# A change to a kernel

A Trainium2 kernel in raw Bass. Each change is traced through the code before it is run; then its result is given, and at the end why.

## The inputs

From the reference program:

~~~python
D_MODEL = 1024
BATCH = 1
SEQ = 512
DEPTH = 1
HEAD_DIM = 64
MOBA_HEADS = D_MODEL // (2 * HEAD_DIM)
DIFF_HEADS = D_MODEL // (4 * HEAD_DIM)
MOBA_WIDTH = MOBA_HEADS * HEAD_DIM
DIFF_QK_WIDTH = DIFF_HEADS * 2 * HEAD_DIM
DIFF_V_DIM = 2 * HEAD_DIM
DIFF_WIDTH = DIFF_HEADS * DIFF_V_DIM
MIX_WIDTH = MOBA_WIDTH + DIFF_WIDTH
IN_PROJ_WIDTH = 3 * MOBA_WIDTH + 2 * DIFF_QK_WIDTH + DIFF_WIDTH
MOBA_BLOCK = 256
MOBA_TOPK = 3
MOBA_QCHUNK = 32
DENSE_QBLOCK = 128
FFN_HIDDEN = ((8 * D_MODEL + 3 * 256 - 1) // (3 * 256)) * 256
ROPE_THETA = 10000.0
RMS_EPS = 1e-6
kernel_name = "hymba_moba_diffattn_swiglu"
_drawn_inputs = setup_inputs
def setup_inputs(seed: int = 0) -> dict:
    key = jax.random.key(seed)
    ks = jax.random.split(key, 17)
    f32 = jnp.float32
    def nrm(k, shape, scale):
        return jax.random.normal(k, shape, f32) * scale
    def gain(k, shape):
        return 1.0 + 0.02 * jax.random.normal(k, shape, f32)
    L = DEPTH
    return {
        "x": jax.random.normal(ks[0], (BATCH, SEQ, D_MODEL), f32),
        "attn_norm": gain(ks[1], (L, D_MODEL)),
        "w_in": nrm(ks[2], (L, D_MODEL, IN_PROJ_WIDTH), D_MODEL ** -0.5),
        "moba_q_norm": gain(ks[3], (L, HEAD_DIM)),
        "moba_k_norm": gain(ks[4], (L, HEAD_DIM)),
        "diff_q_norm": gain(ks[5], (L, HEAD_DIM)),
        "diff_k_norm": gain(ks[6], (L, HEAD_DIM)),
        "lambda_q1": nrm(ks[7], (L, HEAD_DIM), 0.1),
        "lambda_k1": nrm(ks[8], (L, HEAD_DIM), 0.1),
        "lambda_q2": nrm(ks[9], (L, HEAD_DIM), 0.1),
        "lambda_k2": nrm(ks[10], (L, HEAD_DIM), 0.1),
        "diff_subln": gain(ks[11], (L, DIFF_V_DIM)),
        "w_out": nrm(ks[12], (L, MIX_WIDTH, D_MODEL), MIX_WIDTH ** -0.5),
        "ffn_norm": gain(ks[13], (L, D_MODEL)),
        "w_gate": nrm(ks[14], (L, D_MODEL, FFN_HIDDEN), D_MODEL ** -0.5),
        "w_up": nrm(ks[15], (L, D_MODEL, FFN_HIDDEN), D_MODEL ** -0.5),
        "w_down": nrm(ks[16], (L, FFN_HIDDEN, D_MODEL), FFN_HIDDEN ** -0.5),
    }
def setup_inputs(seed=0):
    import zlib
    import numpy as np
    out = dict(_drawn_inputs(seed))
    spreads = {}
    factors = {'attn_norm': 2.757,
     'moba_q_norm': 8.0,
     'moba_k_norm': 8.0,
     'diff_q_norm': 4.857,
     'diff_k_norm': 4.754,
     'lambda_k1': 2.926,
     'lambda_q2': 7.528,
     'lambda_k2': 8.0,
     'diff_subln': 4.741,
     'ffn_norm': 4.152}
    for name, (base, spread) in spreads.items():
        noise = np.random.default_rng([zlib.crc32(name.encode()), seed]).standard_normal(out[name].shape)
        drawn = base * np.exp(spread * noise) if base else spread * noise
        out[name] = __import__('jax').numpy.asarray(drawn.astype(out[name].dtype))
    for name, factor in factors.items():
        out[name] = (out[name] * factor).astype(out[name].dtype)
    return out
~~~

## The kernel

This version passes the check below. Parts that the changes do not touch are left out, as marked.

~~~python
from contextlib import ExitStack
import concourse.bass as bass
from concourse import mybir
ALU = mybir.AluOpType
ACT = mybir.ActivationFunctionType
AX = mybir.AxisListType
F32 = mybir.dt.float32
F32R = mybir.dt.float32r
U32 = mybir.dt.uint32
P = 128
SEQ = 512
D = 1024
# ... lines 13 to 16 left out
TT = SEQ // P
KT = D // P
PAIRS = 8
MOBA_PAIRS = 4
FT = FFN // P
LAMBDA_INIT = 0.8 - 0.6 * 1.0
Q_GAIN, K_GAIN = KT, KT + PAIRS
RSQRT_OPS = 9
# ... lines 25 to 33 stand in the diff
G_OUT = 3 * PAIRS
G_FFN = G_OUT + KT
G_DOWN = G_FFN + 2 * FT
TILES = G_DOWN + FT
UNITS = FT // 2
HALF = SEQ // 2
KTH = KT // 2
SLOTS = 4
# ... lines 42 to 54 left out
PLACE = {q: n for n, q in enumerate(ORDER)}
PRODUCTS = len(ORDER)
AGAIN = SLOTS
FIRST = ((4, 0, 0), (4, 1, 1), (5, 0, 2), (5, 1, 3), (2, 0, 0), (2, 1, 1), (3, 0, 2), (3, 1, 3))
SUM_ORDER = [(u, n) for u in range(1, UNITS) for n in (1, 2, 3, 4)]
SUM_AT = {s: n + 1 for n, s in enumerate(SUM_ORDER)}
# ... lines 61 to 65 left out
HOMES = {("B11", c): c for c in range(CHUNKS)} | {("B21", c): 6 + c for c in range(CHUNKS)} | {
    ("B22", c): (12, 13, 6, 7, 8, 9)[c] for c in range(CHUNKS)}
SUM_HALF = UNITS // 2 + 1
def step_at(q, c):
    return DOWN.index(q) * CHUNKS + c
def chunk_pairs(c):
# ... lines 72 to 78 stand in the diff
            n = 4
            for s in shape[1:]:
                n *= s
            if at is None:
                at = cursor[0]
                cursor[0] += n
            return nc.alloc_sbuf_tensor_at(name, shape, dt, offset=at), at
        def sem(name):
            return ctx.enter_context(nc.semaphore(name))
        X, _ = place("residual", [P, TT, D], F32)
        RAW, _ = place("w_raw", [P, 4, D], F32)
        WH, at_wh = place("w_hi", [P, 4, D], F32R)
        WL, at_wl = place("w_lo", [P, 4, D], F32R)
        ident, _ = place("ident", [P, P], F32)
        mask, _ = place("mask", [P, P], F32)
        cosT, at_cos = place("cos", [P, SEQ], F32)
        sinT, _ = place("sin", [P, SEQ], F32)
        small, _ = place("small", [P, 256], F32)
        QG, at_tmp = place("q_gained", [P, SEQ], F32)
        QR, _ = place("q_rotated", [P, SEQ], F32)
        QS, _ = place("q_roped", [P, SEQ], F32)
        KG, _ = place("k_gained", [P, SEQ], F32)
# ... lines 101 to 106 stand in the diff
        G0, _ = place("gate_first", [P, SEQ], F32, at_tmp + 3 * 2048)
        T1, _ = place("w_sum_1", [P, D], F32, at_tmp + 4 * 2048)
        U1, _ = place("up_second", [P, SEQ], F32, at_tmp + 6 * 2048)
        WO, _ = place("w_out_parts", [P, 2, D], F32R, at_tmp)
        KB = 1024
        SHIFT = 320
        H1, r0 = place("h_parts", [P, KT, 2, SEQ], F32R)
        MIX, r1 = place("mixed_parts", [P, KT, 2, SEQ], F32R)
        SC, _ = place("h2_sum_parts", [P, 5, 2, KTH, HALF], F32R, r0 + SHIFT)
        LATE = [place(f"down_raw_{n}", [P, D], F32, r0 + (4 * n if n < 5 else 34) * KB)[0] for n in range(6)]
        SN, _ = place("hidden_sums", [P, UNITS, HALF], F32, r0 + 22 * KB)
        RAW1, _ = place("w_raw_odd", [P, 4, D], F32, r0 + 40 * KB + SHIFT)
        G1, _ = place("gate_second", [P, SEQ], F32, r0 + 56 * KB + SHIFT)
        U0, _ = place("up_first", [P, SEQ], F32, r0 + 58 * KB + SHIFT)
        V2B, _ = place("q16_kept_1", [P, SEQ], F32, r0 + 60 * KB + SHIFT)
        HID, _ = place("hidden", [P, FT, SEQ], F32, r0 + 62 * KB + SHIFT)
        A1, _ = place("h2_first_parts", [P, 2, KT, HALF], F32R, r0 + 106 * KB + SHIFT)
        AR, _ = place("hidden_parts", [P, SLOTS, 2, SEQ], F32R, r0 + 106 * KB + 512)
        T2, _ = place("w_sum_2", [P, D], F32, at_cos)
        V2 = (V2A, V2B)
        r2 = r1 + 32 * KB
        VF, _ = place("v_turned", [P, TT, P], F32, r2)
        QF, _ = place("q_ready", [P, SEQ], F32, r2 + 8 * KB)
        KF, _ = place("k_ready", [P, SEQ], F32, r2 + 10 * KB)
        SQQ, _ = place("q_squared", [P, SEQ], F32, r2 + 16 * KB)
        SQK, _ = place("k_squared", [P, SEQ], F32, r2 + 18 * KB)
        MSR, _ = place("mean_square_rows", [P, SEQ], F32, r2 + 2 * KB)
        KBC, _ = place("k_rstd_spread", [P, TT, 2, HEAD], F32, r2 + 20 * KB)
        ON, _ = place("o_normed", [P, TT, P], F32, r2 + 22 * KB)
        LAM0, _ = place("lambda_in", [P, 4 * HEAD], F32, r2 + 22 * KB)
        HN2, _ = place("h2_normed", [P, TT, D], F32, r2)
        JUNK2, _ = place("squares2", [P, D], F32, r2 + 16 * KB)
        G2, _ = place("ffn_gain", [P, D], F32, r2 + 20 * KB)
        r3 = r2 + 24 * KB
        H2R, _ = place("h2_by_dim", [P, KT, SEQ], F32, r3)
# ... lines 142 to 152 stand in the diff
        RQ = small[:, 96:104]
        SUM = small[:, 104:112]
        RS = small[:, 112:120]
        MX = small[:, 120:128]
        NB = small[:, 128:136]
        SS = small[:, 136:140]
        SO = small[:, 140:144]
        LP = small[:, 144:148]
        MLAM = small[:, 148:149]
        SUBG = small[:, 149:150]
        NL = small[:, 152:156]
        S2 = small[:, 156:160]
        EX = small[:, 160:176]
        EO = small[:, 176:180]
        XR = small[:, 180:184]
# ... lines 168 to 174 stand in the diff
        raw_in = [sem(f"raw_in{s}") for s in range(4)]
        raw1_in = [sem(f"raw_odd_in{s}") for s in range(4)]
        sums_w = sem("w_sums_ready")
        c_hi = sem("product_hi_ready")
        c_lo = sem("product_lo_ready")
# ... lines 180 to 190 left out
        w_hi = sem("w_hi_ready")
        w_lo = sem("w_lo_ready")
# ... lines 193 to 195 left out
        x_newton = sem("x_newton_step")
        qk_newton = sem("qk_newton_step")
        o_newton = sem("o_newton_step")
        h2_newton = sem("h2_newton_step")
        ex_ready = sem("eps_scaled")
# ... lines 201 to 207 stand in the diff
        lam_exp = sem("lambda_exps")
        lam_step = sem("lambda_step")
        lam_s = sem("lambda_ready")
        q_ev = sem("q_evacuated")
        k_ev = sem("k_evacuated")
# ... lines 213 to 247 left out
        tb_added = [sem(f"down_sum_added{c}") for c in range(CHUNKS)]
        t3_added = [sem(f"down_raw_added{c}") for c in range(CHUNKS)]
        s1_s, s2_s_, s3_s, s4_s = (sem(f"hidden_sum_{n}") for n in (1, 2, 3, 4))
        x11a_s, x12a_s, x22a_s = sem("p1_added"), sem("p16_taken"), sem("p5_added")
        x21a_s = sem("p167_added")
# ... lines 253 to 258 stand in the diff
            if moba:
                return t * 8 + (2 * qt + a + 1)
            return t * 4 + (4 * MOBA_PAIRS + qt + 1)
        def turned_at(qt, moba):
            return 3 * P if moba and qt == 0 else 0
        def maps(moba):
            return range(2) if moba else range(1)
        def unit_raw(u, role):
            return (RAW, RAW1)[u % 2][:, ROLES.index(role)]
        def unit_raw_wait(engine, u, role):
# ... lines 269 to 271 left out
            else:
                engine.wait_ge(raw_in[n], 16 * (LOADS_BEFORE[n] + u // 2 + 1))
# ... lines 274 to 320 left out
        def _(sp):
            def load(g, slot, back):
                if back:
                    sp.wait_ge(w_lo, g - (back - 1))
                sp.dma_start(RAW[:, slot], wt[g]).then_inc(raw_in[slot], 16)
            def rotate(dst, src, evac, pool, done, p):
                sp.wait_ge(evac, p * 2 + 2)
                if from_(p, 1):
# ... lines 329 to 340 stand in the diff
            sp.dma_start(LAM0[:], lams).then_inc(misc_in, 16)
            def pair_loads(p):
                load(p * 3 + 3, 0, 3)
                rotate(QR, QG, q_ev, q_step, q_rot, p)
                load(p * 3 + 4, 1, 3)
                rotate(KR, KG, k_ev, k_step, k_rot, p)
                load(p * 3 + 5, 2, 3)
            pair_loads(0)
            with sp.Fori(1, PAIRS) as p:
                pair_loads(p)
            load(RING3, 3, 0)
            for g in range(RING3 + 1, G_FFN):
                load(g, g % 4, 4)
            def unit_load(u, role):
                n = ROLES.index(role)
                if u == 0:
                    sp.wait_ge(w_lo, G_FFN - 3 + n)
                elif u == 1:
                    sp.wait_ge(wo_s, 2 * TT)
                else:
                    last = {"B11": "Q1", "B21": "Q4", "B12": "Q7", "B22": "Q3"}[role] if u > 2 else role
                    sp.wait_ge(c_lo, PLACE[last, u - 2] + 1)
                    if role == "B11" and u > 2:
                        sp.wait_ge(sums_w, SUM_AT[u - 2, 1])
                g = G_FFN + 4 * u + (role in ("B12", "B22"))
                k = (role in ("B21", "B22")) * KTH * P
                sp.dma_start(unit_raw(u, role).rearrange("p (f n) -> p f n", f=2),
                             wt[g:g + 3:2, :, k:k + KTH * P].rearrange("f p n -> p f n")).then_inc(
                                 (raw_in, raw1_in)[u % 2][n], 16)
            def down_load(role, c):
                home = HOMES[role, c]
                if tenant(home, role) == 2:
                    sp.wait_ge(c_lo, PRODUCTS + step_at("P2", home - 6) + 1)
                elif home < 8:
                    u = UNITS - 2 + home // 4
                    last = ("Q1", "Q4", "Q7", "Q3")[home % 4]
                    sp.wait_ge(c_lo, PLACE[last, u] + 1)
                    if home % 4 == 0:
                        sp.wait_ge(sums_w, SUM_AT[u, 1])
                else:
                    sp.wait_ge(c_used, done(PRODUCTS - 1))
                sp.dma_start(down_raw(role, c).rearrange("p (f n) -> p f n", n=SEQ),
                             down_rows(role, c)).then_inc(down_raw_sem(role, c), 16)
            for u in range(UNITS):
                for role in ROLES:
                    unit_load(u, role)
                if u == 0:
                    sp.wait_ge(o_turn, PAIRS - MOBA_PAIRS)
                    sp.dma_start(G2[:], gain2).then_inc(gain2_in, 16)
# ... lines 390 to 392 left out
            for n, (tt, half, added) in enumerate(((0, 0, 1), (1, 0, 1), (0, 1, 2), (1, 1, 2), (2, 1, 3), (3, 1, 3),
                                                   (2, 0, 4), (3, 0, 5))):
                sp.wait_ge(y_add, added)
                sp.dma_start(out[tt, :, half * SEQ:(half + 1) * SEQ],
                             X[:, tt, half * SEQ:(half + 1) * SEQ]).then_inc(stored, 16)
            sp.wait_ge(stored, 16 * 2 * TT)
# ... lines 399 to 415 left out
        def _(act):
            def split_hi(slot, loads):
                act.wait_ge(raw_in[slot], loads * 16)
                nc.scalar.activation(WH[:, slot], RAW[:, slot], ACT.Copy).then_inc(w_hi, 1)
            def project_hi(p, j):
                if from_(p, 1) or j >= 3:
                    act.wait_ge(w_used, p * 3 + (j - 2))
                split_hi(j % 3, p + (j // 3 + 1))
            def out_hi(g):
                if g == RING3:
                    act.wait_ge(raw_in[3], 16)
                    act.wait_ge(q_step, 3 * PAIRS)
                    act.wait_ge(k_step, 3 * PAIRS)
                    nc.scalar.activation(WO[:, 0], RAW[:, 3], ACT.Copy).then_inc(w_hi, 1)
                else:
                    k = 2 * (g - RING3 - 1)
                    act.wait_ge(raw_in[g % 4], 16 * LOADS_BEFORE[g % 4])
                    act.wait_ge(w_used, G_OUT)
                    nc.scalar.activation(H1[:, k:k + 2, 0], RAW[:, g % 4].rearrange("p (k n) -> p k n", k=2),
                                         ACT.Copy).then_inc(w_hi, 1)
            def product_hi(n):
# ... lines 437 to 447 left out
                nc.scalar.activation(WH[:, n % SLOTS], product_source(n), ACT.Copy).then_inc(c_hi, 1)
            def evacuate(p, j, bank, SQ, G, ev, col, evs, o_used):
# ... lines 450 to 457 left out
                nc.scalar.activation(G[:], ps[:, bank], ACT.Copy, scale=VEC[:, bass.ds(p + col, 1)]).then_inc(ev, 1)
            def q_evac(p, o_used):
                evacuate(p, 0, 0, SQQ, QG, q_ev, Q_GAIN, q_step, o_used)
            def k_evac(p, o_used):
                evacuate(p, 1, 1, SQK, KG, k_ev, K_GAIN, k_step, o_used)
            def v_evac(p):
# ... lines 464 to 466 left out
                nc.scalar.activation(VT[:], ps[:, 0], ACT.Copy).then_inc(v_ev, 1)
            def mean_square_copy(p):
                act.wait_ge(msr_s, p + 1)
                if from_(p, 1):
                    act.wait_ge(ms_s, p)
                rows = HEAD + 2
                nc.scalar.activation(MSR[0:rows], ps[0:rows, 7], ACT.Copy).then_inc(msr_ev, 1)
            def exps(t, v, moba):
                act.wait_ge(nb_s, t * NV + (v + 1))
                for qt in VISITS[v]:
                    W = (qt + 1) * P
# ... lines 478 to 488 left out
            def pt_copy(t, qt, moba):
                for a in maps(moba):
# ... lines 491 to 494 left out
                    nc.scalar.activation(PT[:, a, 0:qt + 1, qt * P:(qt + 1) * P],
                                         ps[:, bank, at:at + (qt + 1) * P].rearrange("p (k q) -> p k q", q=P),
                                         ACT.Copy).then_inc(pt_ev, 1)
            def o_squares(t):
                act.wait_ge(pv_s, t + 1)
                act.wait_ge(ms_s, min(t + 2, PAIRS) if isinstance(t, int) else t + 2)
                for qt in range(TT):
                    qs = slice(qt * P, (qt + 1) * P)
                    ins = nc.scalar.activation(SQQ[:, qs], ps[:, 6, qs], ACT.Square, accum_out=SO[:, qt:qt + 1])
                ins.then_inc(o_sq, 1)
            def mix_hi(t, moba):
                if moba:
                    act.wait_ge(pv_s, t + 1)
                    nc.scalar.activation(MIX[:, t, 0], ps[:, 6], ACT.Copy).then_inc(mh_s, 1)
                else:
                    act.wait_ge(o_turn, t - (MOBA_PAIRS - 1))
                    nc.scalar.activation(MIX[:, t, 0], ps[:, 6], ACT.Copy, scale=SUBG).then_inc(mh_s, 1)
            def x_squares(t, before):
                act.wait_ge(x_in[t], 16)
                if before:
# ... lines 515 to 537 stand in the diff
            exps(0, 0, True)
            exps(0, 1, True)
            pt_copy(0, 0, True)
            pt_copy(0, 1, True)
            q_evac(1, False)
            project_hi(1, 3)
            pt_copy(0, 2, True)
            exps(0, 2, True)
            k_evac(1, False)
            pt_copy(0, 3, True)
            project_hi(1, 4)
            mean_square_copy(1)
            v_evac(1)
            mix_hi(0, True)
            with act.Fori(1, MOBA_PAIRS) as t:
                project_hi(t + 1, 2)
# ... lines 554 to 616 left out
            def h2_raw(tt):
                act.wait_ge(h2_turned, tt + 1)
                nc.scalar.activation(H2R[:, :, tt * P:(tt + 1) * P],
                                     ps[:, 0:2].rearrange("p b (k q) -> p (b k) q", q=P),
                                     ACT.Copy).then_inc(h2r_s, 1)
            def first_hi(tt):
                act.wait_ge(h2r_s, tt + 1)
                qs = slice(tt * P, (tt + 1) * P)
                nc.scalar.activation(A1[:, 0, :, qs], H2R[:, :, qs], ACT.Copy).then_inc(a1_hi, 1)
            def second_hi(tt):
                act.wait_ge(h2r_s, tt + 1)
                qs, qr = slice((tt - 2) * P, (tt - 1) * P), slice(tt * P, (tt + 1) * P)
                nc.scalar.activation(SC[:, 3:5, 0, :, qs], H2R[:, :, qr].rearrange("p (b k) q -> p b k q", b=2),
                                     ACT.Copy).then_inc(a2_hi, 1)
            def sum_hi(i, source, ready, n):
                act.wait_ge(ready, n)
                nc.scalar.activation(SC[:, i, 0], source, ACT.Copy).then_inc(sc_hi, 1)
            def keep_q1(u):
# ... lines 635 to 637 left out
                nc.scalar.activation(C1[:], ps[:, bank("Q1", u)], ACT.Copy).then_inc(c1_s, 1)
# ... lines 639 to 734 left out
        def _(dve):
# ... lines 736 to 768 left out
            def project_lo(p, j):
                split_lo(j % 3, p * 3 + (j + 1))
# ... lines 771 to 778 left out
            def product_lo(n):
                dve.wait_ge(c_hi, n + 1)
                nc.vector.tensor_tensor(WL[:, n % SLOTS], product_source(n), WH[:, n % SLOTS].bitcast(F32),
                                        ALU.subtract).then_inc(c_lo, 1)
            def scales(p):
                dve.wait_ge(ms_s, p + 1)
                if not from_(p, 1):
                    dve.wait_ge(ex_ready, 1)
                means = ps[:, 7].rearrange("p (s c) -> p s c", c=HEAD)[:, :, 0:2]
                y = rsqrt(means, 16, 1.0, qk_newton, p, EX)
                if from_(p, 1):
                    dve.wait_ge(kb_s, p)
                y = y.rearrange("p (t j a) -> p t j a", t=TT, j=2)
                nc.vector.tensor_copy(KBC[:], y[:, :, 1].unsqueeze(3).broadcast_to([P, TT, 2, HEAD])).then_inc(kbc_s, 1)
                if from_(p, 1):
                    dve.wait_ge(ex_s, p * 8)
                nc.vector.tensor_scalar(RQ.rearrange("p (t a) -> p t a", a=2), y[:, :, 0], HEAD ** -0.5, None,
                                        ALU.mult).then_inc(rq_s, 1)
            def rope_cos(p, G, S, ev, step):
                dve.wait_ge(ev, p * 2 + 2)
                nc.vector.tensor_tensor(S[:], G[:], cosT[:], ALU.mult).then_inc(step, 1)
            def rope_sin(p, R, S, ready, rot, step):
                dve.wait_ge(rot, p * 64 + 64)
                nc.vector.tensor_tensor(R[:], R[:], sinT[:], ALU.mult).then_inc(step, 1)
                dve.wait_ge(step, p * 3 + 2)
                nc.vector.tensor_tensor(ready[:], S[:], R[:], ALU.add).then_inc(step, 1)
            def q_rope(p):
                if from_(p, 1):
                    dve.wait_ge(sc_s, p * NV)
                rope_cos(p, QG, QS, q_ev, q_step)
                rope_sin(p, QR, QS, QF, q_rot, q_step)
            def k_rope_cos(p):
                rope_cos(p, KG, KS, k_ev, k_step)
            def k_rope_sin(p):
                rope_sin(p, KR, KS, KS, k_rot, k_step)
            def v_scale(t):
# ... lines 815 to 819 left out
                nc.vector.tensor_tensor(VF[:], ps[:, 7].rearrange("p (t d) -> p t d", t=TT),
                                        XR.unsqueeze(2).broadcast_to([P, TT, P]), ALU.mult).then_inc(vf_s, 1)
            def k_norm(p):
                dve.wait_ge(kb_s, p + 1)
                dve.wait_ge(k_step, p * 3 + 3)
                if from_(p, 1):
                    dve.wait_ge(sc_s, p * NV)
                nc.vector.tensor_tensor(KF[:], KS[:], ps[:, 7], ALU.mult).then_inc(kn_s, 1)
            def maxima(t, v):
                n = t * NV + (v + 1)
                first, blocks = VISITS[v][0], len(VISITS[v])
# ... lines 831 to 838 left out
                for qt in VISITS[v]:
                    s0 = score_at(qt)
                    ins = nc.vector.tensor_reduce(MX[:, 2 * qt:2 * qt + 2], ps[:, 2:4, s0:s0 + (qt + 1) * P], AX.X,
                                                  ALU.max)
                ins.then_inc(mx_s, 1)
                dve.wait_ge(mx_s, n)
                dve.wait_ge(rq_s, t + 1)
                nc.vector.scalar_tensor_tensor(out=NB[:, i], in0=MX[:, i], scalar=-1.0, in1=RQ[:, i], op0=ALU.mult,
                                               op1=ALU.mult).then_inc(nb_s, 1)
            def norm(t, v, moba):
                first, blocks = VISITS[v][0], len(VISITS[v])
                i, last = 2 * first, 2 * (first + blocks)
                dve.wait_ge(ex_s, t * 8 + last)
                nc.vector.reciprocal(RS[:, i:last], SUM[:, i:last]).then_inc(rs_s, 1)
                dve.wait_ge(rs_s, t * NV + (v + 1))
                if not moba:
                    nc.vector.scalar_tensor_tensor(out=NL[:, first:first + blocks], in0=SUM[:, i:last:2], scalar=MLAM,
                                                   in1=RS[:, i + 1:last:2], op0=ALU.mult,
                                                   op1=ALU.mult).then_inc(lr_s, 1)
                    dve.wait_ge(lr_s, t * NV + (v + 1 - NV * MOBA_PAIRS))
                for qt in VISITS[v]:
                    W = (qt + 1) * P
                    p0, p1 = PR[qt % 2][:, 0, 0:W], PR[qt % 2][:, 1, 0:W]
                    if moba:
                        nc.vector.tensor_scalar(p0, p0, RS[:, 2 * qt:2 * qt + 1], None, ALU.mult).then_inc(pn_s, 1)
                        nc.vector.tensor_scalar(p1, p1, RS[:, 2 * qt + 1:2 * qt + 2], None,
                                                ALU.mult).then_inc(pn_s, 1)
# ... lines 866 to 868 left out
                if not moba and v == NV - 1:
                    sums = SUM.rearrange("p (t a) -> p t a", a=2)[:, :, 0]
                    nc.vector.scalar_tensor_tensor(out=EO, in0=sums, scalar=EPS, in1=sums, op0=ALU.mult,
                                                   op1=ALU.mult).then_inc(eo_s, 1)
            def o_norm(t):
# ... lines 874 to 876 left out
                nc.vector.tensor_tensor(ON[:], ps[:, 6].rearrange("p (t d) -> p t d", t=TT), y.unsqueeze(2).broadcast_to([P, TT, P]),
                                        ALU.mult).then_inc(on_s, 1)
            def mix_lo(t, moba):
                dve.wait_ge(mh_s, t + 1)
                if moba:
                    nc.vector.tensor_tensor(MIX[:, t, 1], ps[:, 6], MIX[:, t, 0].bitcast(F32),
                                            ALU.subtract).then_inc(ml_s, 1)
                else:
# ... lines 885 to 902 stand in the diff
            nc.vector.tensor_scalar(EX.rearrange("p (t c) -> p t c", t=TT),
# ... lines 904 to 909 stand in the diff
                                             LAM0[:, 2 * j * HEAD:(2 * j + 1) * HEAD],
                                             LAM0[:, (2 * j + 1) * HEAD:(2 * j + 2) * HEAD], ALU.mult),
                     lam_step, j + 1)
                nc.vector.tensor_reduce(LP[:, j:j + 1], LAM0[:, 2 * j * HEAD:(2 * j + 1) * HEAD], AX.X,
                                        ALU.add).then_inc(lam_dot, 1)
            nc.vector.tensor_scalar(SUBG, VEC[:, 24:25], 1.0 - LAMBDA_INIT, None, ALU.mult)
# ... lines 916 to 928 stand in the diff
            project_lo(1, 2)
            v_scale(0)
            norm(0, 0, True)
            maxima(0, 1)
            norm(0, 1, True)
            maxima(0, 2)
            project_lo(1, 3)
            norm(0, 2, True)
            q_rope(1)
            k_rope_cos(1)
            project_lo(1, 4)
            scales(1)
            k_rope_sin(1)
            k_norm(1)
# ... lines 943 to 1010 left out
            def add_residual(half, tt):
                dve.wait_ge(wo_s, TT * half + tt + 1)
                at = (slice(None), tt, slice(half * SEQ, (half + 1) * SEQ))
                nc.vector.tensor_tensor(X[at], ps[:, OUT_BANKS[half][tt]], X[at], ALU.add).then_inc(res, 1)
            def first_lo(tt):
                dve.wait_ge(a1_hi, tt + 1)
                qs = slice(tt * P, (tt + 1) * P)
                nc.vector.tensor_tensor(A1[:, 1, :, qs], H2R[:, :, qs], A1[:, 0, :, qs].bitcast(F32),
                                        ALU.subtract).then_inc(a1_lo, 1)
            def second_lo(tt):
                dve.wait_ge(a2_hi, tt - 1)
                qs, qr = slice((tt - 2) * P, (tt - 1) * P), slice(tt * P, (tt + 1) * P)
                nc.vector.tensor_tensor(SC[:, 3:5, 1, :, qs], H2R[:, :, qr].rearrange("p (b k) q -> p b k q", b=2),
                                        SC[:, 3:5, 0, :, qs].bitcast(F32), ALU.subtract).then_inc(a2_lo, 1)
            def sums(tt):
                dve.wait_ge(h2r_s, tt + 1)
                first, second = slice((tt - 2) * P, (tt - 1) * P), slice(tt * P, (tt + 1) * P)
                nc.vector.tensor_tensor(SR[:, 0, :, first], H2R[:, 0:KTH, second], H2R[:, KTH:KT, second],
                                        ALU.subtract).then_inc(sa_s, 1)
# ... lines 1030 to 1093 left out
            def down_lo(s):
                n, q, c = PRODUCTS + s, DOWN[s // CHUNKS], s % CHUNKS
                cs = slice(0, chunk_pairs(c) * SEQ)
# ... lines 1097 to 1105 left out
            def hidden_sum_1(part):
                first, count = part_pairs(part)
# ... lines 1108 to 1111 left out
            def hidden_sum_3(part):
                first, count = part_pairs(part)
# ... lines 1114 to 1116 left out
            def hidden_sum_2(part):
                first, count = part_pairs(part)
# ... lines 1119 to 1121 left out
            def hidden_sum_4(part):
                first, count = part_pairs(part)
# ... lines 1124 to 1140 left out
            for tt in range(TT):
# ... lines 1142 to 1148 left out
                nc.vector.scalar_tensor_tensor(out=HN2[:, tt], in0=X[:, tt], scalar=y, in1=G2[:], op0=ALU.mult,
                                               op1=ALU.mult).then_inc(hn, 1)
# ... lines 1151 to 1193 left out
            for s in range(SLOTS, STEPS):
# ... lines 1195 to 1224 left out
                if s == step_at("P4", 3):
                    dve.wait_ge(x22a_s, 1)
                    fold("P7", 1, 1, 0, ALU.subtract, y_add)
                    fold("P7", 1, 0, 0, ALU.add, x21a_s)
            dve.wait_ge(x21a_s, 1)
            for t in range(2):
                dve.wait_ge(y_done, t + 1)
                at = (slice(None), 2 + t, slice(0, SEQ))
                nc.vector.tensor_tensor(X[at], ps[:, 6 + t], X[at], ALU.add).then_inc(y_add, 1)
        @block.tensor
        def _(pe):
            def product(dst, lh, ll, rh, rl, start, stop):
                nc.tensor.matmul(dst, lh, rh, start=start, stop=False, skip_group_check=True)
                nc.tensor.matmul(dst, lh, rl, start=False, stop=False, skip_group_check=True)
# ... lines 1239 to 1247 stand in the diff
                        pe.wait_ge(k_ev, p * 2)
                    if j == 2:
                        pe.wait_ge(q_ev, p * 2 + 2)
                if j == 0 and not from_(p, 1):
                    pe.wait_ge(hh, k + 1)
                    pe.wait_ge(hl, k + 1)
                w = slice(k * P, (k + 1) * P)
                ins = product(ps[:, j % 2], WH[:, j, w], WL[:, j, w], H1[:, k, 0], H1[:, k, 1], k == 0, k == KT - 1)
                if k == KT - 1:
                    ins.then_inc(w_used, 1)
            def mean_square_rows(p):
                pe.wait_ge(k_ev, p * 2 + 1)
                if from_(p, 1):
                    pe.wait_ge(vf_s, p)
                for at, SQ in ((slice(0, 2), SQQ), (slice(HEAD, HEAD + 2), SQK)):
                    ins = nc.tensor.matmul(ps[at, 7], IND, SQ[:], start=True, stop=True, skip_group_check=True)
                ins.then_inc(msr_s, 1)
            def mean_squares(p):
                pe.wait_ge(msr_ev, p + 1)
                rows = HEAD + 2
                for tt in range(TT):
                    ins = nc.tensor.transpose(ps[:, 7, tt * P:tt * P + rows], MSR[0:rows, tt * P:(tt + 1) * P],
                                              ident[0:rows, 0:rows])
                ins.then_inc(ms_s, 1)
            def spread_k(p):
                pe.wait_ge(kbc_s, p + 1)
                for tt in range(TT):
                    ins = nc.tensor.transpose(ps[:, 7, tt * P:(tt + 1) * P],
                                              KBC[:, tt].rearrange("p a e -> p (a e)"), ident[:])
                ins.then_inc(kb_s, 1)
            def turn_v(t):
                pe.wait_ge(v_ev, t + 1)
                pe.wait_ge(kn_s, t + 1)
                for tt in range(TT):
                    ins = nc.tensor.transpose(ps[:, 7, tt * P:(tt + 1) * P], VT[:, tt * P:(tt + 1) * P], ident[:])
                ins.then_inc(v_turn, 1)
            def scores(t, v):
                first = VISITS[v][0]
# ... lines 1286 to 1288 left out
                if from_(t, 1) or v >= 1:
                    pe.wait_ge(ex_s, t * 8 + 2 * first)
                rows = (slice(0, HEAD), slice(HEAD, P))
                for qt in VISITS[v]:
                    W = (qt + 1) * P
                    at = score_at(qt)
                    for a in range(2):
                        ins = nc.tensor.matmul(ps[:, 2 + a, at:at + W], QF[rows[a], qt * P:W], KF[rows[a], 0:W],
                                               start=True, stop=True, skip_group_check=True)
                ins.then_inc(sc_s, 1)
            def turn_p(t, qt, moba):
                for a in maps(moba):
# ... lines 1301 to 1308 left out
                    for kt in range(qt + 1):
                        ins = nc.tensor.transpose(ps[:, bank, at + kt * P:at + (kt + 1) * P],
                                                  PR[qt % 2][:, a, kt * P:(kt + 1) * P], ident[:])
                    ins.then_inc(pt_s, 1)
            def heads_out(t, part, moba):
# ... lines 1314 to 1318 left out
                if moba:
                    for kt in (2 * part, 2 * part + 1):
                        qs = slice(kt * P, SEQ)
                        for a in range(2):
                            rows = slice(a * HEAD, (a + 1) * HEAD)
                            ins = nc.tensor.matmul(ps[rows, 6, qs], VF[:, kt, rows], PT[:, a, kt, qs], start=kt == 0,
                                                   stop=kt == TT - 1, skip_group_check=True)
                else:
                    for qt in ((0, 1, 2), (3,))[part]:
                        qs = slice(qt * P, (qt + 1) * P)
                        for kt in range(qt + 1):
                            ins = nc.tensor.matmul(ps[:, 6, qs], PT[:, 0, kt, qs], VF[:, kt], start=kt == 0,
                                                   stop=kt == qt, skip_group_check=True)
                if part == 1:
                    ins.then_inc(pv_s, 1)
            def turn_o(t):
                pe.wait_ge(on_s, t - (MOBA_PAIRS - 1))
                for qt in range(TT):
                    ins = nc.tensor.transpose(ps[:, 6, qt * P:(qt + 1) * P], ON[:, qt], ident[:])
                ins.then_inc(o_turn, 1)
            def w_out(half, tt, k):
                cs = slice((k % 2) * SEQ, (k % 2 + 1) * SEQ)
                g = G_OUT + KT // 2 * half + k // 2
                if half == 1:
                    wh, wl = H1[:, k, 0], H1[:, k, 1]
                elif g < RING3:
                    wh, wl = WH[:, k // 2, cs], WL[:, k // 2, cs]
                else:
                    wh, wl = WO[:, 0, cs], WO[:, 1, cs]
                pe.wait_ge(w_lo, g + 1)
                pe.wait_ge(ml_s, k + 1)
                qs = slice(tt * P, (tt + 1) * P)
                ins = product(ps[:, OUT_BANKS[half][tt]], MIX[:, k, 0, qs], MIX[:, k, 1, qs], wh, wl, k == 0, k == KT - 1)
                if (half, tt, k) == (0, TT - 1, KT - 3):
# ... lines 1353 to 1372 stand in the diff
            mean_squares(0)
            for n in range(19, 24):
                project(0, n)
            def filler(p):
                done = [0]
                def fill(n):
                    for m in range(done[0], done[0] + n):
                        project(p, m)
# ... lines 1381 to 1502 left out
            def turn_h2(tt):
# ... lines 1504 to 1508 left out
                for k in range(KT):
                    ins = nc.tensor.transpose(ps[:, k // 4, (k % 4) * P:(k % 4 + 1) * P], HN2[:, tt, k * P:(k + 1) * P],
# ... lines 1511 to 1519 left out
            def first_product(i):
                bank, half, slot = FIRST[i]
# ... lines 1522 to 1527 left out
                for f in range(2):
# ... lines 1529 to 1532 left out
                    for k in range(KTH):
# ... lines 1534 to 1538 left out
                        ins = product(ps[:, bank, f * HALF:(f + 1) * HALF], WH[:, slot, w], WL[:, slot, w], rh, rl,
                                      half == 0 and f == 0 and k == 0, k == KTH - 1)
                ins.then_inc(c_used, 1)
            def gate_product(n):
# ... lines 1543 to 1566 left out
                for f in range(2):
                    for k in range(KTH):
# ... lines 1569 to 1575 left out
                        ins = product(ps[:, bank(q, u), f * HALF:(f + 1) * HALF], WH[:, n % SLOTS, w],
                                      WL[:, n % SLOTS, w], rh, rl,
                                      q in ("Q1", "Q2", "Q5") and f == 0 and k == 0, k == KTH - 1)
                ins.then_inc(c_used, 1)
            def down(s, pair, t):
# ... lines 1581 to 1583 left out
                qs, cs = slice(pair * HALF + t * P, pair * HALF + (t + 1) * P), slice(pair * SEQ, (pair + 1) * SEQ)
# ... lines 1585 to 1595 left out
            for s in range(STEPS - TAIL):
# ... lines 1597 to 1606 left out
                for pair in range(chunk_pairs(s % CHUNKS)):
                    for t in range(2):
                        ins = down(s, pair, t)
                ins.then_inc(c_used, 1)
            for s in range(STEPS - TAIL, STEPS):
                down_ready(s)
            for t in range(2):
                for s in range(STEPS - TAIL, STEPS):
                    for pair in range(chunk_pairs(s % CHUNKS)):
                        ins = down(s, pair, t)
                ins.then_inc(y_done, 1)
def kernel(**inputs):
# ... lines 1619 to 1622 left out
    a = {k: _np.ascontiguousarray(v) for k, v in inputs.items()}
    f32 = _np.float32
    def columns(w, c):
        return w[:, c:c + P].reshape(KT, P, P).transpose(1, 0, 2).reshape(P, D)
# ... lines 1627 to 1630 left out
        for j in range(3):
            tiles.append(columns(w_in, base + (j * MOBA_PAIRS + n) * P))
    tiles += [*a["w_out"][0].reshape(KT // 2, 2, P, 2, SEQ).transpose(3, 0, 2, 1, 4).reshape(KT, P, D)]
    for f in range(FT):
        tiles.append(columns(a["w_gate"][0], f * P))
# ... lines 1636 to 1642 stand in the diff
        vec[:, 8 + p] = _np.tile(a[kind + "_q_norm"][0], 2)
        vec[:, 16 + p] = _np.tile(a[kind + "_k_norm"][0], 2)
    vec[:, 24] = a["diff_subln"][0]
    lams = _np.concatenate([a[n][0] for n in ("lambda_q1", "lambda_k1", "lambda_q2", "lambda_k2")])
    inv = (1.0 / (f32(10000.0) ** (_np.arange(0, HEAD, 2, dtype=f32) / f32(HEAD)))).astype(f32)
    ang = _np.arange(SEQ, dtype=f32)[None, :] * inv[:, None]
    cos = _np.tile(_np.cos(ang), (4, 1)).astype(f32)
    sin = _np.tile(_np.concatenate([-_np.sin(ang), _np.sin(ang)]), (2, 1)).astype(f32)
# ... lines 1651 to 1660 stand in the diff
        "mask": mask,
        "cos": cos,
        "sin": sin,
    }
    nc = _bacc.Bacc("TRN2", target_bir_lowering=False, num_devices=1)
    args = [nc.dram_tensor(n, v.shape, _mybir.dt.from_np(v.dtype), kind="ExternalInput").ap() for n, v in arrays.items()]
    out = nc.dram_tensor("out", (TT, P, D), _mybir.dt.float32, kind="ExternalOutput").ap()
    build(nc, *args, out)
    r = _run(nc, [arrays], core_ids=[0])
    return r.results[0]["out"].reshape(1, SEQ, D)
~~~

## The check

Each version is built for the chip and then run in the instruction-level simulator with its race detector on. The run must end, and the outputs must be finite and agree with the reference within bounds. A version can fail by a data race, a semaphore race, a deadlock, NaN or inf, wrong values, a read of memory that it has not written, or a refusal by the build. The simulator fills memory that was never written with NaN and refuses most reads of bytes that still belong to an earlier tile. The race detector takes semaphore waits and drains, with what follows from them, as order. Queue order serves between TensorE's matmuls and transposes, except in the row-tile case below; on another engine it does not order a compute instruction's write after an earlier compute instruction's read, whatever the distance. It also counts as data races, when nothing orders them, two engines on one PSUM bank and 32-partition quadrant, reads included; two matmuls from different row tiles of one tiling mode into one bank and quadrant; and two Pool instructions in which different Q7 cores both read or both write the same 16 partitions, the cores being counted from each operand's start partition. A wait on an engine's compute instruction covers its earlier compute instructions. Most reads of SBUF or PSUM bytes last written under another tensor's name are refused, padding included.

## Change 1, to the kernel above

~~~diff
--- before.py
+++ after.py
@@ -25,9 +25,12 @@
 CUBIC = 3.0 / 8.0
 RSQRT_MAGIC = 0x5F3759DF
 MASKED = -(2.0 ** 127)
-WARM = 4
+WARM = 12
 VISITS = ((0, 1), (2,), (3,))
 NV = len(VISITS)
+FIRST_HALF, SECOND_HALF = slice(0, D // 2), slice(D // 2, D)
+NVEC = 32
+X_CHUNKS = ((0,), (1,), (2, 3), (4, 5), (6, 7))
 def score_at(qt):
     return 2 * P if qt == 0 else 0
 OUT_BANKS = ((0, 1, 7, 2), (4, 5, 6, 3))
@@ -72,7 +75,7 @@
     return min(2, UNITS - 2 * c)
 def tenant(home, role):
     return 1 + (role == "B22" and home in (6, 7, 8, 9))
-def build(nc, x, wt, vec, gain2, lams, ident_in, mask_in, cos_in, sin_in, out):
+def build(nc, x, xt, wt, gain2, lams, ident_in, mask_in, cos_in, sin_in, out):
     with ExitStack() as ctx:
         cursor = [16512]
         def place(name, shape, dt, at=None):
@@ -101,6 +104,7 @@
         KR, _ = place("k_rotated", [P, SEQ], F32)
         KS, _ = place("k_roped", [P, SEQ], F32)
         VT, _ = place("v_by_dim", [P, SEQ], F32)
+        XA, _ = place("vectors_and_x_by_dim", [P, NVEC + 6 * SEQ], F32, at_tmp - 4 * NVEC)
         C1, _ = place("q1_kept", [P, SEQ], F32, at_tmp)
         V3, _ = place("q167_kept", [P, SEQ], F32, at_tmp + 2048)
         V2A, _ = place("q16_kept_0", [P, SEQ], F32, at_tmp + 2 * 2048)
@@ -142,11 +146,13 @@
         SR, _ = place("h2_sums", [P, 4, KTH, HALF], F32, r2 + 2 * KB + SHIFT)
         PT, _ = place("probsT", [P, 2, TT, SEQ], F32, r3)
         JUNK, _ = place("squares", [P, 2, D], F32, r3 + 16 * KB)
+        XB, _ = place("x_by_dim_last", [P, 2 * SEQ], F32, r3)
+        ZERO, _ = place("zeros", [P, P], F32, r2)
         PR0, _ = place("probs_0", [P, 2, SEQ], F32, at_wh + 3 * 4 * D)
         PR1, _ = place("probs_1", [P, 2, SEQ], F32, at_wl + 3 * 4 * D)
         PR = (PR0, PR1)
-        VEC = small[:, 0:28]
-        IND = small[:, 26:28]
+        VEC = XA[:, 0:NVEC]
+        IND = VEC[:, 26:28]
         NA = small[:, 32:48]
         NY = small[:, 64:80]
         NZ = small[:, 80:96]
@@ -168,7 +174,10 @@
         ps = ctx.enter_context(nc.psum_tensor("ps", [P, 8, SEQ], F32))
         x_in = [sem(f"x_in{t}") for t in range(TT)]
         ident_in_s = sem("ident_in")
-        small_in = sem("small_in")
+        xt_in = [sem(f"x_by_dim_in{c}") for c in range(len(X_CHUNKS))]
+        half_in = [sem(f"w_half_in{j}") for j in range(2)]
+        half_hi, half_lo = sem("w_half_hi_ready"), sem("w_half_lo_ready")
+        zero_s = sem("zeros_ready")
         rope_in = sem("rope_in")
         misc_in = sem("misc_in")
         gain2_in = sem("gain2_in")
@@ -201,7 +210,6 @@
         xr_s = sem("x_rstd_kept")
         s2_s = sem("residual_squared")
         hn = sem("h2_normed")
-        x_turned = sem("x_turned")
         hh = sem("h_hi_ready")
         hl = sem("h_lo_ready")
         lam_dot = sem("lambda_dots")
@@ -253,6 +261,10 @@
         y_done = sem("down_rows")
         y_add = sem("output_added")
         stored = sem("stored")
+        def x_by_dim(k):
+            return XA[:, NVEC + k * SEQ:NVEC + (k + 1) * SEQ] if k < 6 else XB[:, (k - 6) * SEQ:(k - 5) * SEQ]
+        def chunk_of(k):
+            return next(c for c, ks in enumerate(X_CHUNKS) if k in ks)
         def from_(t, n):
             return not isinstance(t, int) or t >= n
         def turned(t, qt, a, moba):
@@ -329,12 +341,31 @@
                     sp.wait_ge(pool, p * 3)
                 for b in range(4):
                     sp.dma_start(dst[32 * b:32 * b + 32], src[32 * (b ^ 1):32 * (b ^ 1) + 32]).then_inc(done, 16)
+            def load_x(c):
+                first, last = X_CHUNKS[c][0], X_CHUNKS[c][-1]
+                if c == 0:
+                    sp.dma_start(XA[:, 0:NVEC + SEQ], xt[:, 0:NVEC + SEQ]).then_inc(xt_in[c], 16)
+                elif last < 6:
+                    cs = slice(NVEC + first * SEQ, NVEC + (last + 1) * SEQ)
+                    sp.dma_start(XA[:, cs], xt[:, cs]).then_inc(xt_in[c], 16)
+                else:
+                    sp.dma_start(XB[:], xt[:, NVEC + 6 * SEQ:NVEC + 8 * SEQ]).then_inc(xt_in[c], 16)
+            def load_half(j):
+                sp.dma_start(RAW[:, j, FIRST_HALF], wt[j, :, FIRST_HALF]).then_inc(half_in[j], 16)
+            def load_rest(j):
+                sp.dma_start(RAW[:, j, SECOND_HALF], wt[j, :, SECOND_HALF]).then_inc(raw_in[j], 16)
+            load_x(0)
+            load_half(0)
+            load_x(1)
+            load_x(2)
+            load_half(1)
+            load_rest(0)
+            load_x(3)
+            load_x(4)
+            load_rest(1)
+            load(2, 2, 0)
             for t in range(TT):
                 sp.dma_start(X[:, t], x[t]).then_inc(x_in[t], 16)
-                if t == 1:
-                    load(0, 0, 0)
-            load(1, 1, 0)
-            load(2, 2, 0)
             sp.dma_start(cosT[:], cos_in).then_inc(rope_in, 16)
             sp.dma_start(sinT[:], sin_in).then_inc(rope_in, 16)
             sp.dma_start(mask[:], mask_in).then_inc(misc_in, 16)
@@ -515,23 +546,31 @@
                     act.wait_ge(x_sq, before)
                 nc.scalar.activation(JUNK[:, 0], X[:, t], ACT.Square, accum_out=SS[:, t:t + 1]).then_inc(x_sq, 1)
             act.dma_start(ident[:], ident_in).then_inc(ident_in_s, 16)
-            act.dma_start(small[:, 0:28], vec).then_inc(small_in, 16)
+            def h_hi(k):
+                act.wait_ge(xt_in[chunk_of(k)], 16)
+                nc.scalar.activation(H1[:, k, 0], x_by_dim(k), ACT.Copy, scale=VEC[:, k:k + 1]).then_inc(hh, 1)
+            def early_hi(j, half):
+                act.wait_ge(half_in[j] if half == FIRST_HALF else raw_in[j], 16)
+                ins = nc.scalar.activation(WH[:, j, half], RAW[:, j, half], ACT.Copy)
+                ins.then_inc(half_hi if half == FIRST_HALF else w_hi, 1)
+            for k in range(KT):
+                h_hi(k)
+                if k == 0:
+                    early_hi(0, FIRST_HALF)
+                if k == 3:
+                    early_hi(1, FIRST_HALF)
+                    early_hi(0, SECOND_HALF)
+            early_hi(1, SECOND_HALF)
+            project_hi(0, 2)
             x_squares(0, 0)
-            project_hi(0, 0)
+            q_evac(0, False)
             x_squares(2, 1)
-            act.wait_ge(small_in, 16)
-            for k in range(KT):
-                act.wait_ge(x_turned, k + 1)
-                nc.scalar.activation(H1[:, k, 0], ps[:, k], ACT.Copy, scale=VEC[:, k:k + 1]).then_inc(hh, 1)
-            project_hi(0, 1)
-            project_hi(0, 2)
+            k_evac(0, False)
             x_squares(3, 2)
-            q_evac(0, False)
+            mean_square_copy(0)
             project_hi(0, 3)
             act.wait_ge(lam_dot, 2)
             nc.scalar.activation(LP[:, 2:4], LP[:, 0:2], ACT.Exp).then_inc(lam_exp, 1)
-            k_evac(0, False)
-            mean_square_copy(0)
             v_evac(0)
             project_hi(0, 4)
             project_hi(1, 2)
@@ -885,18 +924,34 @@
                     nc.vector.scalar_tensor_tensor(out=MIX[:, t, 1], in0=ps[:, 6], scalar=SUBG,
                                                    in1=MIX[:, t, 0].bitcast(F32), op0=ALU.mult,
                                                    op1=ALU.subtract).then_inc(ml_s, 1)
+            nc.vector.memset(ZERO[:], 0.0).then_inc(zero_s, 1)
+            def h_lo(k):
+                dve.wait_ge(hh, k + 1)
+                nc.vector.scalar_tensor_tensor(out=H1[:, k, 1], in0=x_by_dim(k), scalar=VEC[:, k:k + 1],
+                                               in1=H1[:, k, 0].bitcast(F32), op0=ALU.mult,
+                                               op1=ALU.subtract).then_inc(hl, 1)
+            def early_lo(j, half):
+                if half == FIRST_HALF:
+                    dve.wait_ge(half_hi, j + 1)
+                else:
+                    dve.wait_ge(w_hi, j + 1)
+                ins = nc.vector.tensor_tensor(WL[:, j, half], RAW[:, j, half], WH[:, j, half].bitcast(F32),
+                                              ALU.subtract)
+                ins.then_inc(half_lo if half == FIRST_HALF else w_lo, 1)
+            for k in range(KT):
+                h_lo(k)
+                if k == 0:
+                    early_lo(0, FIRST_HALF)
+                if k == 3:
+                    early_lo(1, FIRST_HALF)
+                    early_lo(0, SECOND_HALF)
+            early_lo(1, SECOND_HALF)
+            project_lo(0, 2)
             dve.wait_ge(x_in[1], 16)
             nc.vector.scalar_tensor_tensor(out=JUNK[:, 1], in0=X[:, 1], scalar=1.0, in1=X[:, 1], op0=ALU.mult,
                                            op1=ALU.mult, accum_out=SS[:, 1:2]).then_inc(x_sq_dve, 1)
-            project_lo(0, 0)
-            dve.wait_ge(small_in, 16)
-            for k in range(KT):
-                dve.wait_ge(hh, k + 1)
-                nc.vector.scalar_tensor_tensor(out=H1[:, k, 1], in0=ps[:, k], scalar=VEC[:, k:k + 1],
-                                               in1=H1[:, k, 0].bitcast(F32), op0=ALU.mult,
-                                               op1=ALU.subtract).then_inc(hl, 1)
-            project_lo(0, 1)
-            project_lo(0, 2)
+            dve.wait_ge(rope_in, 32)
+            q_rope(0)
             dve.wait_ge(x_sq, 3)
             dve.wait_ge(x_sq_dve, 1)
             y = rsqrt(SS, TT, 1.0 / D, x_newton, 0)
@@ -904,6 +959,11 @@
                                     NA[:, 0:TT].unsqueeze(2).broadcast_to([P, TT, 4]), EPS, None,
                                     ALU.mult).then_inc(ex_ready, 1)
             nc.vector.tensor_copy(XR, y).then_inc(xr_s, 1)
+            scales(0)
+            k_rope_cos(0)
+            k_rope_sin(0)
+            k_norm(0)
+            project_lo(0, 3)
             dve.wait_ge(misc_in, 32)
             for j in range(2):
                 step(nc.vector.tensor_tensor(LAM0[:, 2 * j * HEAD:(2 * j + 1) * HEAD],
@@ -916,13 +976,6 @@
             dve.wait_ge(lam_exp, 1)
             step(nc.vector.tensor_tensor(MLAM, LP[:, 3:4], LP[:, 2:3], ALU.subtract), lam_step, 3)
             nc.vector.tensor_scalar(MLAM, MLAM, -LAMBDA_INIT, None, ALU.add).then_inc(lam_s, 1)
-            project_lo(0, 3)
-            dve.wait_ge(rope_in, 32)
-            q_rope(0)
-            scales(0)
-            k_rope_cos(0)
-            k_rope_sin(0)
-            k_norm(0)
             project_lo(0, 4)
             dve.wait_ge(lam_s, 1)
             maxima(0, 0)
@@ -1239,9 +1292,14 @@
                 return nc.tensor.matmul(dst, ll, rh, start=False, stop=stop, skip_group_check=True)
             def project(p, n):
                 j, k = divmod(n, KT)
-                if k == 0:
+                early = not from_(p, 1) and j < 2
+                if early and k == 0:
+                    pe.wait_ge(half_hi, j + 1)
+                    pe.wait_ge(half_lo, j + 1)
+                if k == (KTH if early else 0):
                     pe.wait_ge(w_hi, p * 3 + (j + 1))
                     pe.wait_ge(w_lo, p * 3 + (j + 1))
+                if k == 0:
                     if j == 0 and from_(p, 1):
                         pe.wait_ge(v_ev, p)
                     if j == 1 and from_(p, 1):
@@ -1353,20 +1411,14 @@
                     ins.then_inc(ring_used, 1)
                 if k == KT - 1:
                     ins.then_inc(wo_s, 1)
-            pe.wait_ge(ident_in_s, 16)
+            pe.wait_ge(zero_s, 1)
             for n in range(WARM):
-                nc.tensor.matmul(ps[:, 0, 0:P], ident[:], ident[:], start=True, stop=True)
-            for tt in range(TT):
-                pe.wait_ge(x_in[tt], 16)
-                for k in range(KT):
-                    ins = nc.tensor.transpose(ps[:, k, tt * P:(tt + 1) * P], X[:, tt, k * P:(k + 1) * P], ident[:])
-                    if tt == TT - 1:
-                        ins.then_inc(x_turned, 1)
-            for n in range(12):
+                nc.tensor.matmul(ps[:, 0, 0:P], ZERO[:], ZERO[:], start=True, stop=True)
+            for n in (*range(0, 4), *range(8, 12), *range(4, 8), *range(12, 16)):
                 project(0, n)
             pe.wait_ge(hl, KT)
-            for n in range(12, 17):
-                project(0, n)
+            project(0, 16)
+            pe.wait_ge(ident_in_s, 16)
             mean_square_rows(0)
             for n in range(17, 19):
                 project(0, n)
@@ -1636,7 +1688,7 @@
         tiles.append(columns(a["w_up"][0], f * P))
     for f in range(FT):
         tiles.append(a["w_down"][0][f * P:(f + 1) * P])
-    vec = _np.zeros((P, 28), f32)
+    vec = _np.zeros((P, 32), f32)
     vec[:, 0:8] = a["attn_norm"][0].reshape(KT, P).T
     for p in range(PAIRS):
         kind = "moba" if p < MOBA_PAIRS else "diff"
@@ -1651,10 +1703,11 @@
     vec[0:HEAD, 26] = 1.0 / HEAD
     vec[HEAD:P, 27] = 1.0 / HEAD
     mask = _np.triu(_np.full((P, P), MASKED, f32), 1)
+    by_dim = a["x"].reshape(SEQ, KT, P).transpose(2, 1, 0).reshape(P, KT * SEQ)
     arrays = {
         "x": a["x"].reshape(TT, P, D),
+        "xt": _np.ascontiguousarray(_np.concatenate([vec, by_dim], axis=1)),
         "wt": _np.stack(tiles),
-        "vec": vec,
         "gain2": _np.ascontiguousarray(_np.broadcast_to(a["ffn_norm"][0], (P, D))),
         "lams": _np.ascontiguousarray(_np.broadcast_to(lams, (P, 4 * HEAD))),
         "ident": _np.eye(P, dtype=f32),
~~~

### Trace

1. The diff, hunk by hunk.
 - `WARM` goes 4 to 12; `FIRST_HALF`, `SECOND_HALF`, `NVEC = 32` and `X_CHUNKS` are new.
 - `build` takes `xt` and drops `vec`.
 - `XA` [P, 3104] F32 is placed at `at_tmp - 128`, `XB` [P, 1024] at `r3`, `ZERO` [P, 128] at `r2`; `VEC` and `IND` become views of `XA`.
 - Semaphores: `small_in` and `x_turned` go; `xt_in[0..4]`, `half_in`, `half_hi`, `half_lo`, `zero_s` arrive.
 - SP: x by dimension is loaded in five chunks, and weight tiles 0 and 1 in halves.
 - ACT: `h_hi` reads SBUF instead of `ps[:, k]`, and `early_hi` is new; squares and evacuations are reordered.
 - DVE: memset of `ZERO`, `h_lo`, `early_lo`; `q_rope(0)` to `k_norm(0)` move ahead of the lambda work.
 - PE: `project` gets half waits. The warm-up uses `ZERO` into bank 0. The 32 transposes of x into banks 0 to 7 are removed, and the project order changes.
 - Host: `vec` is 32 wide and joined with `by_dim`.

2. Layout of `XA`. `small` has 256 floats and ends at `at_tmp`, so `XA[:, 0:32]` lies on `small[:, 224:256]`. The printed views of `small` end at `XR = small[:, 180:184]`. `x_by_dim(k)` for k = 0..5 starts at `at_tmp + 2048k`: exactly QG, QR, QS, KG, KR, KS. `VT` is untouched. `XB` covers the first 4 KiB of `PT`, while `JUNK` starts at r3 + 16 KiB. `ZERO` covers r2 to r2 + 512, and `MSR` starts at r2 + 2 KiB. The names written by DMA are the names read: `XA` by chunks 0 to 3, `XB` by chunk 4. No overlap is live at this point.

3. Host values. `a["x"].reshape(512, 8, 128).transpose(2, 1, 0)` gives [p, k, s], so columns 32 + 512k onward hold dimension 128k + p over the sequence. That is what the removed transposes gave in bank k. Chunk 0 carries 544 columns; chunks 1, 2 and 3 carry k = 1, {2,3}, {4,5}; chunk 4 carries {6,7}. All eight are covered.

4. Half loads. `load_half(0)` raises `half_in[0]` to 16 and `load_rest(0)` raises `raw_in[0]` to 16. ACT: `early_hi(0, FIRST_HALF)` gives `half_hi` 1, `early_hi(1, FIRST_HALF)` gives 2; the second halves give `w_hi` 1 and 2, and `project_hi(0, 2)` gives 3. DVE mirrors this in `half_lo` and `w_lo`. PE at j=0, k=0 waits for 1 and 1; at k=4 it waits `w_hi`, `w_lo` 1; j=1 uses 2. Columns k·128 for k < 4 lie in 0:512, so the halves match.

5. Could the reload of `RAW` slot 0 overtake a half? `load(3, 0, 3)` waits `w_lo` ≥ 1, which is `early_lo(0, SECOND_HALF)`. A wait on that DVE instruction covers the earlier `early_lo(0, FIRST_HALF)`, and their `half_hi` and `w_hi` waits cover ACT's reads. Slot 1 waits for 2. `project_hi(0, 3)` waits `raw_in[0]` ≥ 32, met by tile 0's rest plus tile 3. Closed.

6. Project order n = 0-3, 8-11, 4-7, 12-15. Banks 0 and 1 hold the two open groups, each with its own `start` at k=0, so clearing one bank's bits does not touch the other. `w_used` becomes 1 after n=7 and 2 after n=15, still in j order. H1 for k=4..7 is waited on at n=4..7 before n=12..15 uses it.

7. Is `XA` overwritten while still being read? ACT writes QG in `q_evac(0)`. The waits inside `evacuate` are left out; its read of bank 0 needs `w_used` ≥ 1. With that wait, PE has passed `hh` 8 and `hl` 8, so every read of x by dimension is finished. QR's DMA waits `q_ev` ≥ 2, and QS is written after `q_ev` ≥ 2; KR and KS follow `k_ev` similarly, and KG is written in `k_evac(0)` as QG is in `q_evac(0)`. `PT` and `VF` writes come after PE results far downstream. No race shows.

8. Waits in the new DVE order. `q_rope(0)` needs `q_ev` 2 and `q_rot` 64; SP reaches that rotate after `w_lo` 1. `x_sq` 3 needs `k_evac(0)`, hence `w_used` 2, for which DVE has already issued `w_lo` 2. `scales(0)` needs `ms_s` 1, from `mean_squares(0)`, which needs `msr_ev` 1 from ACT's `mean_square_copy(0)`. That copy now precedes ACT's `lam_dot` wait. `k_norm(0)` needs `kb_s` 1, from `spread_k(0)` in omitted PE lines. ACT's `v_evac(0)` sits behind `lam_dot`, which sits behind `k_norm(0)`. Whether PE asks for `v_ev` before `spread_k(0)` is in omitted lines, so no cycle is shown.

9. Removed block: what else did the transposes supply? They wrote `ps[:, k, tt * P:(tt + 1) * P]` for k = 0..7 and tt = 0..3, all 128 partitions of every bank, bank 7 included. The question is who reads bank 7 first now.
 - `mean_square_rows(0)` writes `ps[at, 7]` for `slice(0, 2)` and `slice(HEAD, HEAD + 2)`: partitions 0-1 and 64-65, with IND two columns wide.
 - `mean_square_copy(0)` then runs `nc.scalar.activation(MSR[0:rows], ps[0:rows, 7], ACT.Copy)` with `rows = HEAD + 2` = 66: partitions 0 to 65, 512 columns.
 - Partitions 2 to 63 of bank 7 therefore need another writer.

10. Candidates for that writer before the copy. The warm-up writes `ps[:, 0, 0:P]`. `project(0, 0..18)` writes `ps[:, j % 2]`, banks 0 and 1. `mean_squares(0)` writes bank 7 only after `msr_ev` 1, which is the copy itself. `spread_k` needs `kbc_s`, `turn_v` needs `kn_s`; both are later. The printed DVE stream before this writes `ZERO`, `H1`, `WL`, `JUNK`, QS, QR, QF and small columns. GpSimd and DMA cannot reach PSUM. A PSUM matmul sets `has_written` over a whole quadrant, but the Trainium skill's page on PSUM says the data on the inactive partitions stays untouched, so the two-row matmul does not fill rows 2 to 31; rows 32 to 63 are in a quadrant not written at all.

11. Does the unwritten data matter? The simulator holds NaN there. The ACT copy reads 62 rows of it and writes it to `MSR[2:64]`. `mean_squares(0)` then transposes `MSR[0:66]` against `ident[0:66, 0:66]`. `scales` picks only columns 0:2 of each 64, so an exact pass-through would leave NaN in ignored columns, while a product with the identity would spread NaN to every mean. Either way the read of never-written PSUM comes first, at the copy, on every schedule. For p ≥ 1 bank 7 holds `turn_v`'s output, so only p = 0 is exposed.

12. Remaining places. The `ZERO` matmul is fp32 by fp32, [128,128], after `zero_s` ≥ 1. `IND` is ordered by `hh`, which follows `xt_in[0]`. `ident_in_s` is waited for before the first transpose, in `mean_squares(0)`. `x_squares` keeps its own `x_in` waits, and `x_in[1]` is waited by DVE.

13. Weighing. The layout, counts and orders of the new loads close. The certain fault is `mean_square_copy(0)` reading partitions 2-63 of bank 7, whose only earlier writer was the removed x transposes. It is expected to surface as a read of never-written memory; NaN on the way is the near alternative. A possible cycle around `lam_dot` rests on omitted lines and is ranked below.

Verdict before the run: it reads memory that it has not written, or goes out of bounds (chance of passing: 10 in 100).

### Result

The version read memory that it had not written, or went out of bounds.

~~~text
RuntimeError: Attempt to read data for psum tensor ps (id: 1) accessed memory that's partially uninitialized
~~~

## Trying a fix

Steps 9 to 11 found this fault. The message names `ps`, partially uninitialized: `mean_square_copy(0)` reads partitions 0 to 65 of bank 7, whose rows 2 to 63 lost their only earlier writer. If the copy stays as it is, a repair must fill all 512 columns first; the warm-up can.

~~~diff
--- before.py
+++ after.py
@@ -1414,5 +1414,5 @@
             pe.wait_ge(zero_s, 1)
             for n in range(WARM):
-                nc.tensor.matmul(ps[:, 0, 0:P], ZERO[:], ZERO[:], start=True, stop=True)
+                nc.tensor.matmul(ps[:, 7, (n % TT) * P:(n % TT + 1) * P], ZERO[:], ZERO[:], start=True, stop=True)
             for n in (*range(0, 4), *range(8, 12), *range(4, 8), *range(12, 16)):
                 project(0, n)
~~~

`WARM` is 12 and `TT` is 4, so the warm-up zeroes every 128-column piece of bank 7 three times on all 128 partitions, ahead of `mean_square_rows(0)` in the same queue. Later `start=True` clears bits, not these data, and `msr_s` orders ACT's read. No engine printed uses bank 7 earlier, and no count or space changes. The main risk is a second fault behind the first, such as a cycle around `lam_dot` in left-out lines. Chance of passing: 87 in 100.

The patched version passed the check.

The pass confirms that zeros in all of bank 7 ahead of `mean_square_copy(0)` remove the refusal, and that nothing behind it fails in the simulator, the order around `lam_dot` included; the patched version was not run on a chip. The patch cures the fault: the rows get defined values with no added wait. All 12 warm-up matmuls remain, so no part of the change is given up.

## Why change 1 failed

The rule is the check's: most operands, an ACT copy's among them, may not read memory that was never written, even where the values are ignored later. Before the change the x transposes filled every partition and column of bank 7, ahead of the copy in the order of PE's queue and `msr_s`.

On a chip the rows would hold leftover PSUM data, copied into `MSR[2:64]`. `scales` reads columns 0:2 of each 64 only. Whether leftover NaN or inf bits could spread through the fp32 transpose with `ident` is not settled here, so harm is unclear (not run).

The trace in hindsight. The forecast before the run was right, and steps 9 and 10 decided it; both hold. Step 8's open doubt about a cycle around `lam_dot`, and step 7's about the waits inside `evacuate`, rested on left-out lines; the patched version keeps both orders and passes, so no deadlock or race occurs there in the simulator. Step 10 relied on left-out DVE lines holding no earlier write to these rows of bank 7, which the message agrees with. Step 11 left open whether NaN would spread; the result stops earlier and does not settle it.

To carry over. When a change removes writes to a PSUM bank, check whether a later read of that bank spans partitions or columns that no remaining earlier write fills, as a copy of 66 rows after matmuls into two pairs of rows does.
